# A change to a kernel

A Trainium2 kernel in Tile. Each change is traced through the code before it is run; then its result is given, and at the end why.

## The inputs

From the reference program:

~~~python
D_MODEL = 1024
BATCH = 1
SEQ = 2048
DEPTH = 1
GRID_W = 64
CTX_LEN = 256
HG_DIM = 128
HG_WIDTH = D_MODEL // 2
HG_HEADS = HG_WIDTH // HG_DIM
MLP_WIDTH = D_MODEL - HG_WIDTH
MLP_HEADS = 4
MLP_DIM = MLP_WIDTH // MLP_HEADS
MLP_CHUNK = 128
SCAN_CHUNK = 32
MIX_WIDTH = HG_WIDTH + MLP_WIDTH
PROJ_WIDTH = 5 * HG_WIDTH + 2 * MLP_WIDTH
D_FF = 2816
CONV_W = 3
EPS = 1e-6
kernel_name = "hybrid_hgrn2_gmlp_dit_prefix"
_drawn_inputs = setup_inputs
def setup_inputs(seed: int = 0) -> dict:
    key = jax.random.key(seed)
    ks = jax.random.split(key, 22)
    nrm = jax.random.normal
    L, D, F = DEPTH, D_MODEL, D_FF
    return {
        "x": nrm(ks[0], (BATCH, SEQ, D), jnp.float32),
        "c": nrm(ks[1], (BATCH, D), jnp.float32),
        "ctx": nrm(ks[2], (BATCH, CTX_LEN, D), jnp.float32),
        "c_ctx": nrm(ks[3], (D,), jnp.float32),
        "w_ada": nrm(ks[4], (L, D, 6 * D), jnp.float32) * (0.5 * D ** -0.5),
        "b_ada": nrm(ks[5], (L, 6 * D), jnp.float32) * 0.02,
        "norm_mix": 1.0 + 0.1 * nrm(ks[6], (L, D), jnp.float32),
        "norm_ffn": 1.0 + 0.1 * nrm(ks[7], (L, D), jnp.float32),
        "w_in": nrm(ks[8], (L, D, PROJ_WIDTH), jnp.float32) * D ** -0.5,
        "lb_logits_fwd": nrm(ks[9], (L, HG_WIDTH), jnp.float32),
        "lb_logits_bwd": nrm(ks[10], (L, HG_WIDTH), jnp.float32),
        "hg_norm": 1.0 + 0.1 * nrm(ks[11], (L, HG_WIDTH), jnp.float32),
        "sgu_norm_g": 1.0 + 0.1 * nrm(ks[12], (L, MLP_WIDTH), jnp.float32),
        "sgu_norm_b": 0.02 * nrm(ks[13], (L, MLP_WIDTH), jnp.float32),
        "w_spatial": nrm(ks[14], (L, MLP_HEADS, MLP_CHUNK, MLP_CHUNK), jnp.float32) * MLP_CHUNK ** -0.5,
        "b_spatial": 1.0 + 0.1 * nrm(ks[15], (L, MLP_HEADS, MLP_CHUNK), jnp.float32),
        "w_out": nrm(ks[16], (L, MIX_WIDTH, D), jnp.float32) * MIX_WIDTH ** -0.5,
        "w_up": nrm(ks[17], (L, D, 2 * F), jnp.float32) * D ** -0.5,
        "conv_w": nrm(ks[18], (L, CONV_W, CONV_W, F), jnp.float32) / CONV_W,
        "conv_b": 0.02 * nrm(ks[19], (L, F), jnp.float32),
        "w_down": nrm(ks[20], (L, F, D), jnp.float32) * F ** -0.5,
        "norm_final": 1.0 + 0.1 * nrm(ks[21], (D,), jnp.float32),
    }
def setup_inputs(seed=0):
    import zlib
    import numpy as np
    out = dict(_drawn_inputs(seed))
    spreads = {}
    factors = {'ctx': 200.0,
     'c_ctx': 123.725,
     'hg_norm': 3.737,
     'sgu_norm_g': 3.804,
     'sgu_norm_b': 25.181,
     'b_spatial': 3.641,
     'conv_b': 8.0}
    for name, (base, spread) in spreads.items():
        noise = np.random.default_rng([zlib.crc32(name.encode()), seed]).standard_normal(out[name].shape)
        drawn = base * np.exp(spread * noise) if base else spread * noise
        out[name] = __import__('jax').numpy.asarray(drawn.astype(out[name].dtype))
    for name, factor in factors.items():
        out[name] = (out[name] * factor).astype(out[name].dtype)
    return out
~~~

## The kernel

This version passes the check below. Parts that the changes do not touch are left out, as marked.

~~~python
from contextlib import ExitStack
import numpy as np
import concourse.bass as bass
from concourse import mybir
from concourse.masks import make_identity
from concourse._compat import with_exitstack
F32 = mybir.dt.float32
F32R = mybir.dt.float32r
BF16 = mybir.dt.bfloat16
U8 = mybir.dt.uint8
AF = mybir.ActivationFunctionType
ALU = mybir.AluOpType
PSUM = bass.MemoryType.PSUM
DRAM = bass.MemoryType.DRAM
P = 128
D = 1024
NK = D // P
SEQ = 2048
TH = SEQ // 2
NCH = TH // P
CTX = 256
HW = 512
NH = 4
FF = 2816
NF = FF // P
GW = 64
RH = TH // GW
EPS = 1e-6
LV = [1, 2, 4, 8, 16, 32, 64]
AL = 512
def level_masks():
    i = np.arange(P)
    m = []
    for b in LV:
        same = (i[:, None] // (2 * b)) == (i[None, :] // (2 * b))
        opp = (i[:, None] // b) != (i[None, :] // b)
        m.append(same & opp)
    m.append(np.eye(P, dtype=bool))
    return np.ascontiguousarray(np.stack(m, 1).reshape(P, 8 * P).astype(np.float32))
def view(t, off, dims):
    return bass.AP(t.tensor, t.offset + off, [list(t.ap[0])] + [list(d) for d in dims])
class Tensor:
    def __init__(self, engine):
        self.engine, self.t = engine, 0.0
    def matmul(self, out, lhsT, rhs, **kw):
        n = 1
        for _, count in rhs.ap[1:]:
            n *= count
        self.t += n / 2400 + 0.0135 if rhs.dtype == F32R else 2 * max(0.112, n / 1200 + 0.005)
        return self.engine.matmul(out, lhsT, rhs, **kw)
    def transpose(self, out, in_, identity):
        self.t += 0.109
        return self.engine.transpose(out, in_, identity)
@with_exitstack
def tile_trunk(ctx, tc, x, c, cx, c_ctx, w_ada, b_ada, norm_mix, norm_ffn, w_in, hg_norm, sgu_g, sgu_b,
               w_sp, b_sp, w_out, w_up, conv_w, conv_b, w_down, norm_final, masks, out):
    nc = tc.nc
    V, S, G, T = nc.vector, nc.scalar, nc.gpsimd, Tensor(nc.tensor)
    ld = nc.sync.dma_start
    st = nc.sync.dma_start
    pin = tc.keep_in_program_order
    x = x[0]
    w_ada, w_in, w_out, w_up, w_down = w_ada[0], w_in[0], w_out[0], w_up[0], w_down[0]
    cst = ctx.enter_context(tc.tile_pool(name="cst", bufs=1))
    dr = ctx.enter_context(tc.tile_pool(name="dr", bufs=1, space=DRAM))
    ident = cst.tile([P, P], F32, name="ident")
    make_identity(nc, ident)
    ones = cst.tile([P, P], F32, name="ones")
    G.memset(ones, 1.0)
    vec = cst.tile([P, 50], F32, name="vec")
    taps = cst.tile([P, 9 * NF], F32, name="taps")
    mhalf = cst.tile([P, 8], F32, name="mhalf")
    G.memset(mhalf, -0.5)
    nmix, nffn, hgn, sgg, sgb, cvb = (vec[:, 0:8], vec[:, 8:16], vec[:, 16:20], vec[:, 20:24], vec[:, 24:28], vec[:, 28:50])
    a1 = cst.tile([P, 2, 8], F32, name="a1")
    s1 = cst.tile([P, 2, 8], F32, name="s1")
    a2 = cst.tile([P, 8], F32, name="a2")
    s2 = cst.tile([P, 8], F32, name="s2")
    cs2 = cst.tile([P, 8, 2], F32, name="cs2")
    g_d = dr.tile([2, D], F32, name="g_d")
    oT_d = [dr.tile([P, NK, TH], F32, name=f"oT{hh}") for hh in range(2)]
    xh_d = dr.tile([P, NK, TH], F32, name="xh_d")
    xl_d = dr.tile([P, NK, TH], F32, name="xl_d")
    wo_d = dr.tile([P, NK, 2, D], F32, name="wo_d")
    xn_d = [dr.tile([P, D], F32, name=f"xn{i}") for i in range(2 * NCH)]
    def rstd(pool, ss, n, scale, bias=EPS):
        r = pool.tile([P, 8], F32, tag="rs", name="rs")
        G.tensor_scalar(out=r[:, :n], in0=ss, scalar1=scale, scalar2=bias, op0=ALU.mult, op1=ALU.add)
        r2 = pool.tile([P, 8], F32, tag="rs2", name="rs2")
        G.tensor_tensor(out=r2[:, :n], in0=r[:, :n], in1=mhalf[:, :n], op=ALU.pow)
        return r2
    def split(hi, lo, raw, eng=None, keep=lambda i: i):
        keep(S.copy(hi, raw))
        (eng or G).tensor_sub(lo, raw, hi.bitcast(F32))
    def mm3(ps, lhi, llo, rhi, rlo, first, last):
        T.matmul(ps, lhi, rhi, start=first, stop=False)
        T.matmul(ps, lhi, rlo, start=False, stop=False)
        T.matmul(ps, llo, rhi, start=False, stop=last)
    class Pump:
        def __init__(self):
            self.tasks, self.soon, self.at = [], [], 0.0
        def add(self, g):
            self.tasks.append(g)
        def later(self, fn, wait):
            self.soon.append((T.t + wait, fn))
        def step(self):
            while self.tasks:
                try:
                    wait = next(self.tasks[0])
                except StopIteration:
                    self.tasks.pop(0)
                    continue
                self.at = T.t + wait
                return
        def slot(self):
            due = [fn for at, fn in self.soon if at <= T.t]
            self.soon = [e for e in self.soon if e[0] > T.t]
            for fn in due:
                fn()
            if self.tasks and T.t >= self.at:
                self.step()
        def drain(self):
            while self.tasks:
                self.step()
        def flush(self):
            while self.soon:
                todo, self.soon = self.soon, []
                for _, fn in todo:
                    fn()
    hg_q, bg_q = Pump(), Pump()
    def slot():
        hg_q.slot()
        bg_q.slot()
    es1, esh, esk, esw = ExitStack(), ExitStack(), ExitStack(), ExitStack()
    with es1:
        ps = es1.enter_context(tc.tile_pool(name="ps1", bufs=1, space=PSUM, reuse_waits="tile"))
        p1 = es1.enter_context(tc.tile_pool(name="p1", bufs=1, reuse_waits="tile"))
        pm = es1.enter_context(tc.tile_pool(name="pm", bufs=1, reuse_waits="tile"))
        pk = esk.enter_context(tc.tile_pool(name="pk", bufs=1, side="right", reuse_waits="tile"))
        ph = esh.enter_context(tc.tile_pool(name="ph", bufs=1, side="right", reuse_waits="tile"))
        wa = [p1.tile([P, NK, TH], F32, tag=t, name="wa", align_bytes=AL) for t in ("xl", "xh")]
        wsT = pm.tile([P, NH, P], F32, name="wsT")
        rh = pm.tile([P, NH, P], F32, name="rh")
        msk = pm.tile([P, 8, P], U8, name="msk")
        hf = [pm.tile([P, P], F32, name=f"hf{h}") for h in range(NH)]
        hb = [pm.tile([P, P], F32, name=f"hb{h}") for h in range(NH)]
        tb0 = [pm.tile([P, NCH], F32, name=f"tb0_{h}") for h in range(NH)]
        def bank(tag):
            return ps.tile([P, 512], F32, tag=tag, name=tag, bufs={"pj": 3, "sc": 2, "mi": 3}[tag])
        def raw_tile():
            return p1.tile([P, D], F32, tag="raw", name="raw", bufs=3)
        w_n, w_raw, w_free = [0], {}, [0, 1]
        def load_raw(key):
            raw = raw_tile().rearrange("p (k c) -> p k c", c=P)
            ld(raw, w_in[:, key[0]:key[0] + P].rearrange("(k p) c -> p k c", p=P))
            w_raw[key] = raw
        def split_w(key):
            if key not in w_raw:
                load_raw(key)
            raw, at = w_raw.pop(key), w_free.pop(0)
            hi = p1.tile([P, NK, P], F32R, tag=f"whi{at}", name="whi", align_bytes=AL)
            lo = p1.tile([P, NK, P], F32R, tag=f"wlo{at}", name="wlo", align_bytes=AL)
            w_n[0] += 1
            split(hi, lo, raw, V if w_n[0] < 8 or w_n[0] < 20 and w_n[0] % 2 else G)
            return hi, lo, at
        def x_sums():
            return pm.tile([P, 8], F32, tag="xss", name="xss", bufs=2)
        def x_square(xs, ss, i0=0):
            for i, xt in enumerate(xs):
                jk = pm.tile([P, D], BF16, tag="acc", name="xjk")
                S.activation(jk, xt, AF.Square, accum_out=ss[:, i0 + i:i0 + i + 1])
        def x_scale(xs, ss):
            r = rstd(pm, ss[:, :len(xs)], len(xs), 1.0 / D)
            for i, xt in enumerate(xs):
                V.tensor_scalar(out=xt, in0=xt, scalar1=r[:, i:i + 1], scalar2=None, op0=ALU.mult)
        def x_mod(pt, which, k, hi, lo, n, eng):
            fl = pm.tile([P, 512], F32, tag="sig", name="xfl", bufs=2)
            V.tensor_scalar(out=fl[:, :n], in0=pt, scalar1=a1[:, which, k:k + 1], scalar2=s1[:, which, k:k + 1],
                            op0=ALU.mult, op1=ALU.add)
            split(hi, lo, fl[:, :n], eng)
        def rows_of(src, t0, n):
            return [src[(t0 + i) * P:(t0 + i + 1) * P, :] for i in range(n)]
        cc = pm.tile([P, 2, 8], F32, name="cc")
        ld(cc[:, 0, :], c[0].rearrange("(p k) -> p k", k=8))
        ld(cc[:, 1, :], c_ctx.rearrange("(p k) -> p k", k=8))
        sg = pm.tile([P, 2, 8], F32, name="sg")
        S.activation(sg, cc, AF.Sigmoid)
        V.tensor_mul(cs2.rearrange("p k w -> p w k"), cc, sg)
        wv = w_ada.rearrange("(p k) e -> p k e", k=8)
        wts, rows = {}, {}
        pct = [bank("mi"), bank("mi"), bank("mi"), bank("sc")]
        xc = [raw_tile() for i in range(2)]
        acc = ph.tile([P, 2, 512], F32, tag="S", name="acc")
        G.memset(acc, 0.0)
        def load_ada(g, n):
            for q in range(2):
                t = wa[n // 2][:, 4 * (n % 2) + 2 * q:4 * (n % 2) + 2 * q + 2, :]
                wts[g, q] = t.rearrange("p a (b e) -> p (a b) e", e=512)
                ld(wts[g, q], wv[:, 4 * q:4 * q + 4, g * 512:(g + 1) * 512])
        def load_bias(g, tag):
            rows[g] = pm.tile([2, 512], F32, tag=tag, name="rows", bufs=2 if tag == "ot" else 1)
            ld(rows[g], b_ada[0:1, g * 512:(g + 1) * 512].broadcast_to([2, 512]))
        def ada_rows(g):
            pa = bank("pj")
            for k in range(8):
                T.matmul(pa[:2, :], cs2[:, k, :], wts[g, k // 4][:, k % 4, :], start=(k == 0), stop=(k == 7))
            V.tensor_add(rows[g], rows[g], pa[:2, :])
            pv = bank("pj")
            for j in range(4):
                T.transpose(pv[:, 2 * j:2 * j + 2], rows[g][:, j * P:(j + 1) * P], ident[:2, :2])
            put_ada(g, [pv[:, w:8:2] for w in range(2)])
        def put_ada(g, cols):
            sl = slice(4 * (g % 2), 4 * (g % 2) + 4)
            for w in range(2):
                if g < 2:
                    V.tensor_copy(s1[:, w, sl], cols[w])
                else:
                    V.scalar_tensor_tensor(out=a1[:, w, sl], in0=cols[w], scalar=1.0, in1=nmix[:, sl],
                                           op0=ALU.add, op1=ALU.mult)
        chl = pk.tile([P, NK, CTX], F32R, tag="F", name="ch", align_bytes=AL)
        cll = ph.tile([P, NK, CTX], F32R, tag="Q", name="cl", align_bytes=AL)
        def ctx_mod(k):
            x_mod(pct[k // 2][:, (k % 2) * 256:(k % 2) * 256 + 256], 1, k, chl[:, k, :], cll[:, k, :], CTX,
                  V if k % 2 else G)
        load_ada(2, 0)
        for i in range(2):
            ld(xc[i], cx[0][i * P:(i + 1) * P, :])
        load_bias(2, "ot")
        for w in range(2):
            ld(acc[0:1, w, :], b_ada[0:1, 0:512])
        load_ada(0, 1)
        vr = pm.tile([50, P], F32, tag="gu", name="vr", bufs=2)
        for a, n, r0 in ((norm_mix[0], 8, 0), (norm_ffn[0], 8, 8), (hg_norm[0], 4, 16), (sgu_g[0], 4, 20),
                         (sgu_b[0], 4, 24), (conv_b[0], 22, 28)):
            ld(vr[r0:r0 + n, :], a.rearrange("(r p) -> r p", p=P))
        load_ada(1, 2)
        load_bias(1, "ot")
        load_raw((0, CTX))
        load_ada(3, 3)
        load_bias(3, "acc")
        nxt = {}
        pv = bank("sc")
        T.transpose(pv[:, :50], vr, ident[:50, :50])
        V.tensor_copy(vec, pv[:, :50])
        ada_rows(2)
        ss = x_sums()
        x_square(xc, ss)
        x_scale(xc, ss)
        for k in range(NK):
            for i in range(2):
                o = (k % 2) * 256 + i * P
                T.transpose(pct[k // 2][:, o:o + P], xc[i][:, k * P:(k + 1) * P], ident)
        for k in range(8):
            for w in range(2):
                V.scalar_tensor_tensor(out=acc[:, w, :], in0=wts[0, k // 4][:, k % 4, :], scalar=cs2[:, k, w:w + 1],
                                       in1=acc[:, w, :], op0=ALU.mult, op1=ALU.add)
        nxt[0, CTX] = split_w((0, CTX))
        load_raw((HW, CTX))
        load_raw((2 * HW, CTX))
        xg = [ph.tile([P, D], F32, tag=t, name="xg", bufs=2) for t in ("vt", "vt", "sgt", "sgt")]
        x_rows = [x[i * P:(i + 1) * P, :] for i in range(2 * NCH)]
        for i in range(4):
            ld(xg[i], x_rows[i])
        ada_rows(1)
        pz = bank("pj")
        for w in range(2):
            for j in range(4):
                o = 2 * (4 * w + j)
                T.matmul(pz[:, o:o + 2], acc[:, w, j * P:(j + 1) * P], ones[:, :2], start=True, stop=True)
        put_ada(0, [pz[:, 8 * w:8 * w + 8:2] for w in range(2)])
        for k in range(4):
            ctx_mod(k)
        nxt[HW, CTX] = split_w((HW, CTX))
        ada_rows(3)
        for k in range(4, NK):
            ctx_mod(k)
        xl = p1.tile([P, NK, TH], F32R, tag="xl", name="xl", align_bytes=AL)
        xh = p1.tile([P, NK, TH], F32R, tag="xh", name="xh", align_bytes=AL)
        def x_first(g0, xs):
            for k in range(NK):
                pt = bank("mi")
                for i in range(4):
                    T.transpose(pt[:, i * P:(i + 1) * P], xs[i][:, k * P:(k + 1) * P], ident)
                sl = slice(g0 * P, g0 * P + 512)
                x_mod(pt, 0, k, xh[:, k, sl], xl[:, k, sl], 512, V if k % 2 else G)
                if k % 2:
                    yield 1.6
        done = set()
        def x_start():
            xk = [pk.tile([P, 2, D], F32, tag="K", name="xk", bufs=2, align_bytes=AL) for i in range(2)]
            xs = [xk[i // 2][:, i % 2, :] for i in range(4)]
            ss, ss2 = x_sums(), x_sums()
            for q in range(2):
                x_square(xg[2 * q:2 * q + 2], ss, 2 * q)
                for i in range(2 * q, 2 * q + 2):
                    ld(xs[i], x_rows[4 + i])
                if q:
                    x_scale(xg, ss)
                yield 2.0
            for i, w in enumerate(x_first(0, xg)):
                if i in (1, 2):
                    x_square(xs[2 * i - 2:2 * i], ss2, 2 * i - 2)
                if i == 3:
                    x_scale(xs, ss2)
                yield w
            done.add("x0a")
            yield 3.0
            yield from x_first(4, xs)
        def x_second():
            xk = pk.tile([P, 2, D], F32, tag="K", name="xk2", bufs=2, align_bytes=AL)
            sp = pk.tile([P, 4, 512], F32R, tag="K", name="sp", bufs=2, align_bytes=AL)
            xs = [xk[:, 0, :], xk[:, 1, :]]
            n = 0
            for g in range(0, NCH, 2):
                for i in range(2):
                    ld(xs[i], x_rows[NCH + g + i])
                yield 6.0
                ss = x_sums()
                x_square(xs, ss)
                x_scale(xs, ss)
                yield 6.0
                for k in range(0, NK, 2):
                    pt = bank("mi")
                    for kk in range(2):
                        for i in range(2):
# ... lines 326 to 335 left out
        def misc():
            for l in range(0, 8, 4):
                mf = pm.tile([P, 4, P], F32, tag="gu", name="mf", bufs=2)
# ... lines 339 to 341 left out
            wsr = pm.tile([P, NH, P], F32, tag="nt", name="wsr", bufs=2)
            ld(wsr, w_sp[0].rearrange("h p q -> p h q"))
            bsb = pm.tile([P, NH, P], F32, tag="nt", name="bsb", bufs=2)
# ... lines 345 to 358 left out
        def conv_taps():
            cw = conv_w[0].rearrange("a b (f p) -> (a b f) p", p=P)
            for i in range(2):
                tr = pm.tile([99, P], F32, tag="nt", name="tr", bufs=2)
                ld(tr, cw[i * 99:(i + 1) * 99, :])
                yield 5.0
                pv = bank("mi")
                T.transpose(pv[:, :99], tr, ident[:99, :99])
                V.tensor_copy(taps[:, i * 99:(i + 1) * 99], pv[:, :99])
        def level_update(arr, W, B, tot, kk):
            n = W // (2 * B)
            nb = W // B
            o = view(arr, 0, [[2 * B, n], [W + B, 2], [1, B]])
            if kk:
                t = view(tot, nb + 1, [[2, n], [-(nb + 1), 2], [0, B]])
            else:
                t = view(tot, 1, [[2, n], [nb - 1, 2], [0, B]])
            V.tensor_mul(o, o, t)
        def next_tot(tot, W, B):
            nb = W // B
            od = B in (1, 4, 16, 64)
            t2 = ph.tile([P, 2 * (W // (2 if od else 4))], F32, tag=f"T{int(od)}", name="tot")
            t2 = t2[:, :nb].rearrange("p (d n) -> p d n", d=2)
            V.tensor_mul(t2, tot[:, :, 0::2], tot[:, :, 1::2])
            return t2
        def run_banks(banks, peek=None):
            keys = [(b[0], b[2]) for b in banks]
            tail = [(peek, 512)] if peek is not None else []
            for i, (col, n0, n, sink, pre) in enumerate(banks):
# ... lines 388 to 407 left out
                if keys[i] not in keys[i + 1:]:
                    w_free.append(nxt.pop(keys[i])[2])
        def tile_banks(col, sink, W=TH, pre=None):
            return [(col, n0, min(512, W), sink, pre if n0 == 0 else None) for n0 in range(0, W, 512)]
        def sink_gate(F, K, d_t, d_k):
            def f(n0, n, pj):
                S.activation(F[:, d_t, n0:n0 + n], pj, AF.Sigmoid)
                S.activation(K[:, d_k, n0:n0 + n], pj, AF.Sigmoid, scale=-1.0)
            return f
        def sink_gate_x(F, K, d_t, d_k):
            def f(n0, n, pj):
                S.activation(F[:, d_t, n0:n0 + n], pj, AF.Sigmoid)
                if d_k == 0:
                    o = view(K, n0, [[2, n // 2], [TH + 1, 2]])
                else:
                    o = view(K, n0 + TH, [[2, n // 2], [1 - TH, 2]])
                S.activation(o, pj.rearrange("p (m h) -> p m h", h=2), AF.Sigmoid, scale=-1.0)
            return f
        def level_keys(K, B, tot):
            W, nb = TH, TH // B
            K2 = pk.tile([P, 2, W], F32, tag="K", name="K2", bufs=2, align_bytes=AL)
# ... lines 429 to 445 left out
        def sink_v(vt):
            def f(n0, n, pj):
                vc = pm.tile([P, 512], F32, tag="vv", name="vv", bufs=2)
                S.copy(vc[:, :n], pj)
                def g():
                    pt = bank("mi")
                    for i in range(n // P):
                        T.transpose(pt[:, i * P:(i + 1) * P], vc[:, i * P:(i + 1) * P], ident)
                    S.copy(vt[:, n0:n0 + n], pt[:, :n])
                hg_q.later(g, 2.2)
            return f
        def ctx_state(h, F, K, vt):
# ... lines 458 to 467 left out
            kt = ph.tile([P, 512], F32, tag="on", name="ckt", bufs=2)
# ... lines 469 to 475 left out
            for d, dst in ((0, hf[h]), (1, hb[h])):
                a, b = (0, 1) if d == 0 else (1, 0)
                t = ph.tile([P, P], F32, tag="cdh", name="cdh", bufs=2)
# ... lines 479 to 482 left out
        def need(q, what):
            while what not in done:
                assert q.tasks
                q.step()
        def marked(g, what):
            yield from g
            done.add(what)
        cS = ph.tile([P, 4, CTX], F32, tag="S", name="cS")
        cf = ph.tile([P, NCH + 1, P], F32, tag="fs", name="cf")
        cb = ph.tile([P, NCH + 1, P], F32, tag="bst", name="cb")
# ... lines 493 to 500 left out
            def pre(h=h):
                if h >= 2:
                    need(hg_q, ("ctx", h - 2))
                if h:
                    F, K, vt = sets[(h - 1) % 2]
                    hg_q.add(marked(ctx_state(h - 1, F, K, vt), ("ctx", h - 1)))
# ... lines 507 to 510 left out
        def ctx_last():
            hg_q.add(marked(ctx_state(NH - 1, *sets[1]), ("ctx", NH - 1)))
        qb_d = [dr.tile([P, TH], F32, name=f"qb{h}") for h in range(NH)]
        op_d = [dr.tile([P, TH], F32, name=f"op{h}") for h in range(NH)]
        dh_d = [dr.tile([P, TH], F32, name=f"dh{h}") for h in range(NH)]
        sg_d = [dr.tile([P, TH], F32, name=f"sg{h}") for h in range(NH)]
        def sgu(hh, h):
            z, u = {}, {}
            def both(n0):
                if n0 in z and n0 in u:
                    zt = z.pop(n0)
                    G.tensor_mul(zt, zt, u.pop(n0))
                    st(oT_d[hh][:, 4 + h, n0:n0 + 512], zt)
            def su(n0, n, pj):
                u[n0] = pm.tile([P, 512], F32, tag="gu", name="gu", bufs=2)
                S.activation(u[n0], pj, AF.Gelu)
                both(n0)
            def sv(n0, n, pj):
                gv = pm.tile([P, 512], F32, tag="vv", name="gv", bufs=2)
                S.activation(gv, pj, AF.Gelu)
                def ln():
# ... lines 532 to 534 left out
                    bs = pm.tile([P, 4, 6], F32, tag="bs", name="bs", bufs=2)
                    mv = pm.tile([P, 4, 2], F32, tag="mv", name="mv", bufs=2)
# ... lines 537 to 540 left out
                    nt = pm.tile([P, 512], F32, tag="nt", name="nt", bufs=2)
# ... lines 542 to 544 left out
                    def mix():
                        pz = bank("mi")
                        for i in range(4):
                            T.matmul(pz[:, i * P:(i + 1) * P], nt[:, i * P:(i + 1) * P], wsT[:, h, :],
                                     start=True, stop=True)
                        V.scalar_tensor_tensor(out=nt.rearrange("p (c q) -> p c q", q=P),
                                               in0=pz.rearrange("p (c q) -> p c q", q=P), scalar=sgg[:, h:h + 1],
                                               in1=view(rh, h * P, [[0, 4], [1, P]]), op0=ALU.mult, op1=ALU.add)
                        z[n0] = nt
                        both(n0)
# ... lines 555 to 557 left out
        def o_norm(o):
            ss = ph.tile([P, 4], F32, tag="oss", name="oss", bufs=2)
            for i in range(4):
                jk = ph.tile([P, P], BF16, tag="ojk", name="ojk", bufs=2)
                S.activation(jk, o[:, i * P:(i + 1) * P], AF.Square, accum_out=ss[:, i:i + 1])
            r = rstd(ph, ss, 4, 1.0 / P)
            on = ph.tile([P, 512], F32, tag="on", name="on", bufs=2)
            V.tensor_mul(on.rearrange("p (c q) -> p c q", q=P), o.rearrange("p (c q) -> p c q", q=P),
                         view(r, 0, [[1, 4], [0, P]]))
            return on
        def o_gate(hh, h, g0, on, sg):
            pt = bank("mi")
            for i in range(4):
                T.transpose(pt[:, i * P:(i + 1) * P], on[:, i * P:(i + 1) * P], ident)
            ot = pm.tile([P, 512], F32, tag="ot", name="ot", bufs=2)
            V.scalar_tensor_tensor(out=ot, in0=pt, scalar=hgn[:, h:h + 1], in1=sg[:, g0:g0 + 512],
                                   op0=ALU.mult, op1=ALU.mult)
            st(oT_d[hh][:, h, g0:g0 + 512], ot)
# ... lines 576 to 588 left out
        def hg(hh, h, F, K, qs, vt, sgt):
            kd = ph.tile([P, TH], F32, tag="T1", name="kd")
            G.tensor_add(kd, K[:, 0, :], K[:, 1, :])
            Q = ph.tile([P, 2, TH], F32, tag="Q", name="Q", align_bytes=AL)
# ... lines 593 to 595 left out
            sc = ph.tile([P, NCH, P], F32, tag="S", name="sc")
# ... lines 597 to 605 left out
            for l, B in enumerate(LV):
# ... lines 607 to 619 left out
                K = level_keys(K, B, tot)
# ... lines 621 to 624 left out
            kt = pk.tile([P, 2, TH], F32, tag="K", name="kt", bufs=2, align_bytes=AL)
# ... lines 626 to 636 left out
            fs = ph.tile([P, NCH + 1, P], F32, tag="fs", name="fs")
            bs_ = ph.tile([P, NCH + 1, P], F32, tag="bst", name="bs_")
# ... lines 639 to 658 left out
            for g in range(0, NCH, 4):
# ... lines 660 to 670 left out
                else:
                    ot = pm.tile([P, 512], F32, tag="ot", name="op", bufs=2)
# ... lines 673 to 681 left out
        def wo_load(t):
            ld(t.bitcast(F32), wo_d[:, len(wo)])
            wo.append(t)
        def wo_early(tag):
            wo_load(pk.tile([P, 2, D], F32R, tag=tag, name="wo", bufs=2 if tag == "K" else 1, align_bytes=AL))
        def deferred(h):
            t = ph.tile([P, 2, TH], F32, tag="Q", name="Qb", align_bytes=AL)
            Qb, sgt = t[:, 0, :], t[:, 1, :]
            op = ph.tile([P, TH], F32, tag="S", name="op")
            bs_ = ph.tile([P, NCH + 1, P], F32, tag="bst", name="bs2")
# ... lines 692 to 712 left out
        def ada_block(e):
            col = 2 * D + e * 512
            acc = pm.tile([P, 512], F32, tag="acc", name="acc")
# ... lines 716 to 727 left out
            if e in (0, 1, 6, 7):
                T.matmul(pa[:1, :], ones[:, :1], acc, start=True, stop=True)
                gr = pm.tile([P, 512], F32, tag="ot", name="gr", bufs=2)
# ... lines 731 to 741 left out
        def w_out_ops():
            for k in range(NK):
                for n in range(2):
# ... lines 745 to 750 left out
                    hi = pm.tile([P, 512], F32, tag="acc", name="wo_hi")
# ... lines 752 to 756 left out
        def silu(dst, scale):
            def f(n0, n, pj):
                t = pm.tile([P, 512], F32, tag="sig", name="sig", bufs=2)
                S.activation(t, pj, AF.Sigmoid)
                V.scalar_tensor_tensor(out=dst[:, n0:n0 + n], in0=pj, scalar=scale, in1=t, op0=ALU.mult, op1=ALU.mult)
            return f
        def head(hh, h):
# ... lines 764 to 766 left out
            def pre_v():
                if before[0] >= 0:
                    need(hg_q, (before[0], before[1], "end"))
                t["sgt"] = ph.tile([P, TH], F32, tag="sgt", name="sgt", bufs=2)
                t["vt"] = ph.tile([P, TH], F32, tag="vt", name="vt", bufs=2)
            def pre_q():
                if prev[0] >= 0:
                    need(hg_q, (prev[0], prev[1], "diag"))
                t["qs"] = ph.tile([P, TH], F32, tag="qs", name="qs")
            def pre_g():
                if prev[0] >= 0:
                    need(hg_q, (prev[0], prev[1], "keys"))
                else:
                    need(bg_q, "x1")
                    for e in range(8):
                        bg_q.add(ada_block(e))
                    bg_q.add(w_out_ops())
                    bg_q.add(conv_taps())
                t["F"] = pk.tile([P, 2, TH], F32, tag="F", name="F", align_bytes=AL)
                t["K"] = pk.tile([P, 2, TH], F32, tag="K", name="K", bufs=2, align_bytes=AL)
            def post():
                hg_q.add(marked(hg(hh, h, t["F"], t["K"], t["qs"], t["vt"], t["sgt"]), (hh, h, "end")))
                if hh == 1:
                    hg_q.add(deferred(h))
            front = tile_banks(4 * HW + h * P, lambda: silu(t["sgt"], 1.0), TH, pre_v)
            front += tile_banks(2 * HW + h * P, lambda: sink_v(t["vt"]))
            front += tile_banks(3 * HW + h * P, lambda: silu(t["qs"], float(P) ** -0.5), TH, pre_q)
# ... lines 794 to 796 left out
        def sgu_banks(hh, h):
            t = {}
            def pre():
                need(bg_q, "misc")
                t["s"] = sgu(hh, h)
            cu, cv = 5 * HW + h * P, 6 * HW + h * P
            return tile_banks(cv, lambda: t["s"][1], TH, pre) + tile_banks(cu, lambda: t["s"][0])
        def with_post(banks, post):
            col, n0, n, sink, pre = banks[0]
            def both():
                post()
                if pre is not None:
                    pre()
            return [(col, n0, n, sink, both)] + banks[1:]
# ... lines 811 to 821 left out
        def sgu_part(hh, h, which):
            if (hh, h) not in half_s:
                half_s[hh, h] = sgu_banks(hh, h)
            return half_s[hh, h][:2] if which == "v" else half_s[hh, h][2:]
# ... lines 826 to 852 left out
        def open_wo():
# ... lines 854 to 856 left out
            pw = esw.enter_context(tc.tile_pool(name="pw", bufs=1, side="right", reuse_waits="tile"))
            first_o.append(lambda: pw.tile([P, 2, NK, P], F32R, tag="o", name="o", align_bytes=AL))
            early = len(wo)
            def load():
                raw = raw_tile().rearrange("p (k c) -> p k c", c=P)
                ld(raw, oT_d[0][:, :, 0:P])
                for k in range(early, NK):
                    wo_load(pw.tile([P, 2, D], F32R, name=f"wo{k}", align_bytes=AL))
                yield 17.0
                o = first_o[0]()
                split(o[:, 0], o[:, 1], raw, V, pin)
                first_o.append(o)
                yield 0.0
# ... lines 870 to 872 left out
        def wo_hook():
            if pre0 is not None:
                pre0()
            nxt[seq[-1][0], 512] = split_w((seq[-1][0], 512))
            open_wo()
# ... lines 878 to 882 left out
    pb = ctx.enter_context(tc.tile_pool(name="pb", bufs=1, reuse_waits="tile"))
    px = esx.enter_context(tc.tile_pool(name="px", bufs=1, reuse_waits="tile"))
    ps2 = esp.enter_context(tc.tile_pool(name="ps2", bufs=1, space=PSUM, reuse_waits="tile"))
    NR = 4
    xah = pb.tile([P, NR, 4, 512], F32R, tag="xah", name="xah", align_bytes=AL)
    xal = pb.tile([P, NR - 1, 4, 512], F32R, tag="xal", name="xal", align_bytes=AL)
    def ubank():
        return ps2.tile([P, 512], F32, tag="up", name="up", bufs=4)
    def dbank():
        return ps2.tile([P, 2, 512], F32, tag="dn", name="dn", bufs=2)
    def a_tiles():
        return tuple(px.tile([P, 4, P], F32R, tag=w, name=w, bufs=4, align_bytes=AL) for w in ("Ah", "Al"))
    def v_tile():
        return px.tile([P, TH + GW], F32, tag="cv", name="cv", bufs=3)
    def c_tile():
        return px.tile([P, NK, P], F32R, tag="fl", name="fl", bufs=2, align_bytes=AL)
    def raw_tile2(j):
        return px.tile([P, 4, 2 * P], F32, tag=f"raw{j}", name="raw")
    class Unit:
        def __init__(self, hh, kind, p, slots):
            self.slots = slots
            self.hh, self.kind, self.f = hh, kind, 2 * p
            self.raw, self.A, self.s2 = [], {}, None
        def load_half(self, k):
            col = self.f * P + (FF if self.kind == "g" else 0)
            raw = raw_tile2(self.slots[k])
            ld(raw, w_up[k * 512:(k + 1) * 512, col:col + 2 * P].rearrange("(k p) c -> p k c", p=P))
            self.raw.append(raw)
        def load(self):
            for k in range(2):
                self.load_half(k)
        def prep(self, i):
# ... lines 915 to 918 left out
            if i == 1:
                self.s2 = (c_tile()[:, :4, :].bitcast(F32) if self.slots[0] == 1 else
                           px.tile([P, 4, P], F32, tag="s1", name="s2"))
# ... lines 922 to 940 left out
        at = first[n] if n < 2 else [14 * (n // 2) + 2 * i + 3 * (n % 2) for i in range(7)]
        prods += [(at[i], u, i) for i in range(7)]
    prods = [(u, i) for _, u, i in sorted(prods, key=lambda t: t[0])]
    LOOK = 3
# ... lines 945 to 949 left out
    yd = [dr.tile([P, 2, 7, 4, 512], F32, name=f"yd{hh}") for hh in range(2)]
    def prep(n):
        if n < len(prods):
            prods[n][0].prep(prods[n][1])
            if n in raw_at:
                raw_at[n]()
    with tc.tile_pool(name="po", bufs=1, reuse_waits="tile") as po:
        def second_norm(hh, g0, xs, ss, bank_, first, step):
# ... lines 958 to 962 left out
            for k in range(4):
# ... lines 964 to 977 left out
                hi = px.tile([P, 7, P], F32R, tag="yst", name="yst", bufs=2, align_bytes=AL)
# ... lines 979 to 988 left out
        tiles = [(0, g) for g in range(NCH)] + [(1, g) for g in range(NCH)]
        nt_ = len(tiles)
        def fetch_o(t):
            hh, g = tiles[t]
            raw = raw_tile2(2 * (t % 2 == 0)).rearrange("p a b -> p (a b)").rearrange("p (k c) -> p k c", c=P)
            ld(raw, oT_d[hh][:, :, g * P:(g + 1) * P])
            return raw
        def split_o(t, raw):
            o = po.tile([P, 2, NK, P], F32R, tag="o", name="o", align_bytes=AL) if t % 2 else first_o[0]()
            split(o[:, 0], o[:, 1], raw, V, pin)
            return o
        def fetch_x(t):
            xt = raw_tile2(2 if t == nt_ - 1 else 1 + 2 * (t % 2))
            ld(xt.rearrange("p a b -> p (a b)"), x[t * P:(t + 1) * P, :])
            return xt.rearrange("p a b -> p (a b)")
# ... lines 1004 to 1006 left out
        xs = []
        for t, (hh, g) in enumerate(tiles):
            if g % 2 == 0:
                ss = px.tile([P, 2], F32, tag="ss", name="ss", bufs=2)
# ... lines 1011 to 1045 left out
    gs_d = [dr.tile([P, 2, GW], F32, name=f"gs{f}") for f in range(NF)]
    as_d = [dr.tile([P, GW], F32, name=f"as{f}") for f in range(NF)]
    m_d = [dr.tile([P, SEQ], F32, name=f"m{f}") for f in range(NF)]
    pf = esx.enter_context(tc.tile_pool(name="pf", bufs=1, reuse_waits="tile"))
    B = [[xah[:, i] if i < NR else None, xal[:, i] if i < NR - 1 else None] for i in range(7)]
    far = [(i, w) for i in range(7) for w in range(2) if B[i][w] is None]
    for i, w in far:
        B[i][w] = pf.tile([P, 4, 512], F32R, name=f"y{'hl'[w]}{i}", align_bytes=AL if (i, w) == far[0] else None)
    def load_b(hh, i, w):
        ld(B[i][w].bitcast(F32), yd[hh][:, w, i])
    for i, w in far:
        load_b(0, i, w)
    RW = GW + 2
    gp = [pf.tile([P, RH + 2, RW], F32, name=f"gp{i}") for i in range(4)]
# ... lines 1060 to 1062 left out
    def g_rows(hh, f, n2):
        return view(gp[f % 4], (1 + 2 * n2) * RW + 1, [[4 * RW, 4], [RW, 2], [1, GW]])
    def v_cols(hh, f, n2):
        return view(vals[hh, f], hh * GW + n2 * P, [[2 * P, 4], [1, P]])
    vals, work, tapped = {}, [], set()
    out_v, back = [0], []
    def edge(hh, f):
        e = edges[:, f % 4]
        if hh:
            ld(e[:, 0, :], gs_d[f][:, 1, :])
            ld(e[:, 1, :], as_d[f])
        return e
# ... lines 1075 to 1105 left out
    def conv_step():
        while work:
            for w in work[:2]:
                try:
                    if next(w) != "full":
                        return True
                except StopIteration:
                    work.remove(w)
                    break
            else:
                return False
        return False
    def need(which, key):
        while key not in which:
            if not conv_step():
                back.pop(0)
                out_v[0] -= 1
    def put_m(hh, f):
        vt = vals[hh, f]
        if hh == 0:
            st(m_d[f][:, :TH - GW], vt[:, :TH - GW])
            st(as_d[f], vt[:, TH - GW:TH])
        else:
            st(m_d[f][:, TH - GW:], vt)
        back.append(now[0] + 6)
    def quad(p, kind):
        return p.rearrange("p (j c) -> p j c", c=P) if kind == "a" else p.rearrange("p (j r c) -> p j r c", r=2, c=GW)
    def after(u, i, p):
        hh, f, kind = u.hh, u.f, u.kind
        if i == 0:
            t = pf.tile([P, 2 * 512], F32, tag="keep", name="keep", bufs=2)
# ... lines 1137 to 1145 left out
        c, n2, add = {1: (0, 0, u.u), 4: (1, 1, u.u3), 5: (0, 1, u.u3), 6: (1, 0, u.u)}[i]
# ... lines 1147 to 1172 left out
    NX = NR + NR - 1
    def wd_tile(f):
        if f in (0, NR):
            tag, n = ("xah", NR) if f == 0 else ("xal", NR - 1)
            t = pb.tile([P, n, 2, D], F32R, tag=tag, name="wd_" + tag, align_bytes=AL)
            for i in range(n):
                wd[f + i] = t[:, i, 0, :], t[:, i, 1, :]
        elif f >= NX:
            wd[f] = tuple(pd_.tile([P, D], F32R, name=f"w{w}{f}") for w in "hl")
        return wd[f]
    def load_w(f, raw):
        ld(raw, w_down[f * P:(f + 1) * P, :])
        raws["w", f] = raw
    def load_m(tg, f, raw):
        ld(raw, m_d[f][:, tg * 512:(tg + 1) * 512])
        raws[tg, f] = raw
    def cast_w(f):
        raw = raws.pop(("w", f))
        V.tensor_mul(raw, raw, g2[0])
        split(*wd_tile(f), raw, V)
    def cast_m(tg, f, hi, lo):
        split(hi, lo, raws.pop((tg, f)), V)
        ms[tg, f] = hi, lo
    def down(pds, i, tg, f, halves=(0, 1)):
        m, w = ms[tg, f], wd[f]
        for n in halves:
            mm3(pds[i][:, n, :], m[0][:, i * P:(i + 1) * P], m[1][:, i * P:(i + 1) * P],
                w[0][:, n * 512:(n + 1) * 512], w[1][:, n * 512:(n + 1) * 512], f == 0, f == NF - 1)
# ... lines 1201 to 1205 left out
    NP = len(prods)
# ... lines 1207 to 1211 left out
    for n, (u, i) in enumerate(prods):
# ... lines 1213 to 1217 left out
        hi, lo = u.A[i]
# ... lines 1219 to 1223 left out
        if n == 12:
            edges = px.tile([P, 7, P], F32R, tag="yst", name="edges", bufs=2, align_bytes=AL).bitcast(F32)
# ... lines 1226 to 1245 left out
    ps3 = ctx.enter_context(tc.tile_pool(name="ps3", bufs=1, space=PSUM, reuse_waits="tile"))
    def groups():
        return [ps3.tile([P, 2, 512], F32, tag="dn", name="dn", bufs=4) for i in range(4)]
# ... lines 1249 to 1253 left out
    pd_ = ctx.enter_context(tc.tile_pool(name="pd", bufs=1, reuse_waits="tile"))
    def row_tile():
        return pd_.tile([P, D], F32, tag="xt", name="xt", bufs=3)
    def vec_tile(src):
        t = pd_.tile([P, D], F32, tag="vb", name="vb")
        ld(t, src.broadcast_to([P, D]))
        return t
    seq = [(tg, f) for tg in range(4) for f in range(NF)]
    def load(n):
        if n < len(seq):
            tg, f = seq[n]
            if tg == 0:
                load_w(f, row_tile())
            load_m(tg, f, pd_.tile([P, 512], F32, tag="mr", name="mr", bufs=2))
    def cast(n):
        if n < len(seq):
            tg, f = seq[n]
            if tg == 0:
                cast_w(f)
            cast_m(tg, f, *(pd_.tile([P, 512], F32R, tag=t, name=t, bufs=2) for t in ("mh", "ml")))
    xts = {}
    def residual(ti, halves=None):
        xts[ti] = halves or [row_tile()]
        w = D // len(xts[ti])
        for j, t in enumerate(xts[ti]):
            ld(t, xn_d[ti][:, j * w:j * w + w])
    def finish(ti, pd):
        xt = xts.pop(ti)
        ss = pd_.tile([P, 2], F32, tag="ss", name="ss", bufs=3)
# ... lines 1283 to 1309 left out
    for n in range(3, len(seq)):
        tg, f = seq[n]
        if f == NF - 1 and tg == 3:
            residual(15, [pd_.tile([P, 512], F32, tag="mr", name="mr", bufs=2) for i in range(2)])
# ... lines 1314 to 1354 left out
_INS = ["x", "c", "ctx", "c_ctx", "w_ada", "b_ada", "norm_mix", "norm_ffn", "w_in", "hg_norm", "sgu_norm_g", "sgu_norm_b",
        "w_spatial", "b_spatial", "w_out", "w_up", "conv_w", "conv_b", "w_down", "norm_final"]
def kernel(**inputs):
# ... lines 1358 to 1363 left out
    args = [nc.dram_tensor(n, a.shape, mybir.dt.from_np(a.dtype), kind="ExternalInput").ap() for n, a in arrays.items()]
    out = nc.dram_tensor("out_0_dram", (1, SEQ, D), F32, kind="ExternalOutput").ap()
# ... lines 1366 to 1370 left out
~~~

## The check

Each version is built for the chip and then run in the instruction-level simulator with its race detector on. The run must end, and the outputs must be finite and agree with the reference within bounds. A version can fail by a data race, a semaphore race, a deadlock, NaN or inf, wrong values, a read of memory that it has not written, or a refusal by the build. The simulator fills memory that was never written with NaN and refuses most reads of bytes that still belong to an earlier tile. Tile gives a tile its slot at its first write; tiles of one tag take their slots in the order in which the code first writes them, while other ready work may be reordered; a deadlock over slots is found when the kernel is built. The race detector takes semaphore waits and drains, with what follows from them, as order. Queue order serves between TensorE's matmuls and transposes, except in the row-tile case below; on another engine it does not order a compute instruction's write after an earlier compute instruction's read, whatever the distance. It also counts as data races, when nothing orders them, two engines on one PSUM bank and 32-partition quadrant, reads included; two matmuls from different row tiles of one tiling mode into one bank and quadrant; and two Pool instructions in which different Q7 cores both read or both write the same 16 partitions, the cores being counted from each operand's start partition. A wait on an engine's compute instruction covers its earlier compute instructions. Most reads of SBUF or PSUM bytes last written under another tensor's name are refused, padding included.

## Change 1, to the kernel above

~~~diff
--- before.py
+++ after.py
@@ -154,14 +154,14 @@
             raw = raw_tile().rearrange("p (k c) -> p k c", c=P)
             ld(raw, w_in[:, key[0]:key[0] + P].rearrange("(k p) c -> p k c", p=P))
             w_raw[key] = raw
-        def split_w(key):
+        def split_w(key, eng=None):
             if key not in w_raw:
                 load_raw(key)
             raw, at = w_raw.pop(key), w_free.pop(0)
             hi = p1.tile([P, NK, P], F32R, tag=f"whi{at}", name="whi", align_bytes=AL)
             lo = p1.tile([P, NK, P], F32R, tag=f"wlo{at}", name="wlo", align_bytes=AL)
             w_n[0] += 1
-            split(hi, lo, raw, V if w_n[0] < 8 or w_n[0] < 20 and w_n[0] % 2 else G)
+            split(hi, lo, raw, eng or (V if w_n[0] < 8 or w_n[0] < 20 and w_n[0] % 2 else G))
             return hi, lo, at
         def x_sums():
             return pm.tile([P, 8], F32, tag="xss", name="xss", bufs=2)
@@ -184,31 +184,36 @@
         ld(cc[:, 0, :], c[0].rearrange("(p k) -> p k", k=8))
         ld(cc[:, 1, :], c_ctx.rearrange("(p k) -> p k", k=8))
         sg = pm.tile([P, 2, 8], F32, name="sg")
-        S.activation(sg, cc, AF.Sigmoid)
-        V.tensor_mul(cs2.rearrange("p k w -> p w k"), cc, sg)
         wv = w_ada.rearrange("(p k) e -> p k e", k=8)
-        wts, rows = {}, {}
+        wts, rows, pa, nxt = {}, {}, {}, {}
         pct = [bank("mi"), bank("mi"), bank("mi"), bank("sc")]
         xc = [raw_tile() for i in range(2)]
         acc = ph.tile([P, 2, 512], F32, tag="S", name="acc")
         G.memset(acc, 0.0)
-        def load_ada(g, n):
-            for q in range(2):
-                t = wa[n // 2][:, 4 * (n % 2) + 2 * q:4 * (n % 2) + 2 * q + 2, :]
+        def load_ada(g, qs=(0, 1)):
+            for q in (qs,) if isinstance(qs, int) else qs:
+                t = wa[g // 2][:, 4 * (g % 2) + 2 * q:4 * (g % 2) + 2 * q + 2, :]
                 wts[g, q] = t.rearrange("p a (b e) -> p (a b) e", e=512)
                 ld(wts[g, q], wv[:, 4 * q:4 * q + 4, g * 512:(g + 1) * 512])
         def load_bias(g, tag):
             rows[g] = pm.tile([2, 512], F32, tag=tag, name="rows", bufs=2 if tag == "ot" else 1)
             ld(rows[g], b_ada[0:1, g * 512:(g + 1) * 512].broadcast_to([2, 512]))
-        def ada_rows(g):
-            pa = bank("pj")
-            for k in range(8):
-                T.matmul(pa[:2, :], cs2[:, k, :], wts[g, k // 4][:, k % 4, :], start=(k == 0), stop=(k == 7))
-            V.tensor_add(rows[g], rows[g], pa[:2, :])
+        def ada_products(g, q):
+            if q == 0:
+                pa[g] = bank("pj")
+            for k in range(4 * q, 4 * q + 4):
+                T.matmul(pa[g][:2, :], cs2[:, k, :], wts[g, q][:, k % 4, :], start=(k == 0), stop=(k == 7))
+        def ada_columns(g):
+            V.tensor_add(rows[g], rows[g], pa.pop(g)[:2, :])
             pv = bank("pj")
             for j in range(4):
                 T.transpose(pv[:, 2 * j:2 * j + 2], rows[g][:, j * P:(j + 1) * P], ident[:2, :2])
             put_ada(g, [pv[:, w:8:2] for w in range(2)])
+        def ada_sums(k0, k1):
+            for k in range(k0, k1):
+                for w in range(2):
+                    V.scalar_tensor_tensor(out=acc[:, w, :], in0=wts[1, k // 4][:, k % 4, :], scalar=cs2[:, k, w:w + 1],
+                                           in1=acc[:, w, :], op0=ALU.mult, op1=ALU.add)
         def put_ada(g, cols):
             sl = slice(4 * (g % 2), 4 * (g % 2) + 4)
             for w in range(2):
@@ -219,61 +224,70 @@
                                            op0=ALU.add, op1=ALU.mult)
         chl = pk.tile([P, NK, CTX], F32R, tag="F", name="ch", align_bytes=AL)
         cll = ph.tile([P, NK, CTX], F32R, tag="Q", name="cl", align_bytes=AL)
-        def ctx_mod(k):
-            x_mod(pct[k // 2][:, (k % 2) * 256:(k % 2) * 256 + 256], 1, k, chl[:, k, :], cll[:, k, :], CTX,
-                  V if k % 2 else G)
-        load_ada(2, 0)
-        for i in range(2):
-            ld(xc[i], cx[0][i * P:(i + 1) * P, :])
-        load_bias(2, "ot")
-        for w in range(2):
-            ld(acc[0:1, w, :], b_ada[0:1, 0:512])
-        load_ada(0, 1)
-        vr = pm.tile([50, P], F32, tag="gu", name="vr", bufs=2)
-        for a, n, r0 in ((norm_mix[0], 8, 0), (norm_ffn[0], 8, 8), (hg_norm[0], 4, 16), (sgu_g[0], 4, 20),
-                         (sgu_b[0], 4, 24), (conv_b[0], 22, 28)):
-            ld(vr[r0:r0 + n, :], a.rearrange("(r p) -> r p", p=P))
-        load_ada(1, 2)
-        load_bias(1, "ot")
-        load_raw((0, CTX))
-        load_ada(3, 3)
-        load_bias(3, "acc")
-        nxt = {}
-        pv = bank("sc")
-        T.transpose(pv[:, :50], vr, ident[:50, :50])
-        V.tensor_copy(vec, pv[:, :50])
-        ada_rows(2)
-        ss = x_sums()
-        x_square(xc, ss)
-        x_scale(xc, ss)
-        for k in range(NK):
-            for i in range(2):
-                o = (k % 2) * 256 + i * P
-                T.transpose(pct[k // 2][:, o:o + P], xc[i][:, k * P:(k + 1) * P], ident)
-        for k in range(8):
-            for w in range(2):
-                V.scalar_tensor_tensor(out=acc[:, w, :], in0=wts[0, k // 4][:, k % 4, :], scalar=cs2[:, k, w:w + 1],
-                                       in1=acc[:, w, :], op0=ALU.mult, op1=ALU.add)
-        nxt[0, CTX] = split_w((0, CTX))
-        load_raw((HW, CTX))
-        load_raw((2 * HW, CTX))
+        def ctx_mod(k, eng):
+            x_mod(pct[k // 2][:, (k % 2) * 256:(k % 2) * 256 + 256], 1, k, chl[:, k, :], cll[:, k, :], CTX, eng)
         xg = [ph.tile([P, D], F32, tag=t, name="xg", bufs=2) for t in ("vt", "vt", "sgt", "sgt")]
         x_rows = [x[i * P:(i + 1) * P, :] for i in range(2 * NCH)]
-        for i in range(4):
-            ld(xg[i], x_rows[i])
-        ada_rows(1)
-        pz = bank("pj")
-        for w in range(2):
-            for j in range(4):
-                o = 2 * (4 * w + j)
-                T.matmul(pz[:, o:o + 2], acc[:, w, j * P:(j + 1) * P], ones[:, :2], start=True, stop=True)
-        put_ada(0, [pz[:, 8 * w:8 * w + 8:2] for w in range(2)])
-        for k in range(4):
-            ctx_mod(k)
-        nxt[HW, CTX] = split_w((HW, CTX))
-        ada_rows(3)
-        for k in range(4, NK):
-            ctx_mod(k)
+        with tc.manual_schedule():
+            load_ada(2)
+            for i in range(2):
+                ld(xc[i], cx[0][i * P:(i + 1) * P, :])
+            vr = pm.tile([50, P], F32, tag="gu", name="vr", bufs=2)
+            for a, n, r0 in ((norm_mix[0], 8, 0), (norm_ffn[0], 8, 8), (hg_norm[0], 4, 16), (sgu_g[0], 4, 20),
+                             (sgu_b[0], 4, 24), (conv_b[0], 22, 28)):
+                S.dma_start(vr[r0:r0 + n, :], a.rearrange("(r p) -> r p", p=P))
+            load_bias(2, "ot")
+            for q in range(2):
+                load_ada(0, q)
+                load_ada(1, q)
+            load_bias(0, "ot")
+            for w in range(2):
+                ld(acc[0:1, w, :], b_ada[0:1, 512:1024])
+            load_bias(3, "acc")
+            load_ada(3)
+            load_raw((0, CTX))
+            S.activation(sg, cc, AF.Sigmoid)
+            V.tensor_mul(cs2.rearrange("p k w -> p w k"), cc, sg)
+            ss = x_sums()
+            x_square(xc, ss)
+            ada_products(2, 0)
+            pv = bank("sc")
+            T.transpose(pv[:, :50], vr, ident[:50, :50])
+            V.tensor_copy(vec, pv[:, :50])
+            ada_products(2, 1)
+            ada_columns(2)
+            x_scale(xc, ss)
+            ada_sums(0, 4)
+            ada_products(0, 0)
+            for k in range(NK):
+                for i in range(2):
+                    o = (k % 2) * 256 + i * P
+                    T.transpose(pct[k // 2][:, o:o + P], xc[i][:, k * P:(k + 1) * P], ident)
+            load_raw((HW, CTX))
+            ada_products(0, 1)
+            ada_columns(0)
+            ada_sums(4, 5)
+            for k in range(4):
+                ctx_mod(k, G)
+                if k == 1:
+                    ada_sums(5, 6)
+            ada_products(3, 0)
+            load_raw((2 * HW, CTX))
+            for i in range(4):
+                ld(xg[i], x_rows[i])
+            ada_sums(6, 8)
+            nxt[0, CTX] = split_w((0, CTX), G)
+            ada_products(3, 1)
+            pz = bank("pj")
+            for w in range(2):
+                for j in range(4):
+                    o = 2 * (4 * w + j)
+                    T.matmul(pz[:, o:o + 2], acc[:, w, j * P:(j + 1) * P], ones[:, :2], start=True, stop=True)
+            ada_columns(3)
+            put_ada(1, [pz[:, 8 * w:8 * w + 8:2] for w in range(2)])
+            for k in range(4, NK):
+                ctx_mod(k, V)
+            nxt[HW, CTX] = split_w((HW, CTX), V)
         xl = p1.tile([P, NK, TH], F32R, tag="xl", name="xl", align_bytes=AL)
         xh = p1.tile([P, NK, TH], F32R, tag="xh", name="xh", align_bytes=AL)
         def x_first(g0, xs):
~~~

### Trace

1. Hunks in the diff's order.
 a. `split_w(key, eng=None)`: the engine of the low-part subtraction can be passed in. Tags `raw`, `whi{at}`, `wlo{at}`.
 b. The sigmoid and the `cs2` product move down. `nxt` and `pa` become dicts made early.
 c. `load_ada(g, qs)` places weight group g at `wa[g // 2]`, half `g % 2`. This uses tags `xl` and `xh`.
 d. `ada_rows` splits into `ada_products` and `ada_columns` (tag `pj`, 3 banks). `ada_sums` now reads `wts[1, ...]` into `acc`.
 e. `ctx_mod` takes its engine as an argument.
 f. The start-up sequence goes under `with tc.manual_schedule():` in a new order. The six `vr` loads go to the Scalar queue. Groups 0 and 1 swap methods. `load_bias(0, "ot")` replaces `load_bias(1, "ot")`. `load_bias(3, "acc")` stays.

2. Group placement. `load_ada(0, 0)` takes `wa[0][:, 0:2]`, `load_ada(0, 1)` takes `[:, 2:4]`, `load_ada(1, 0)` takes `[:, 4:6]` and `load_ada(1, 1)` takes `[:, 6:8]`. Groups 2 and 3 fill `wa[1]` likewise. Each piece is 2 x 1024 = 4 x 512 columns, so `"p a (b e) -> p (a b) e"` gives index k % 4 in 0..3. No overlap: 8 pieces cover 16 rows of 1024. `qs` as an int becomes a one-element tuple. Closed by the slice arithmetic.

3. Are the values of groups 0 and 1 right after the swap? `acc[0:1, w, :]` gets `b_ada[0:1, 512:1024]`, the bias of group 1, and `ada_sums` uses `wts[1, k // 4]`. The calls are (0,4), (4,5), (5,6), (6,8), so k = 0..7 occurs once each. The ones matmul sums over partitions, and `put_ada(1, ...)` writes `s1[:, w, 4:8]`. Group 0 takes `rows[0]` with bias 0:512 and writes `s1[:, w, 0:4]`. For k < 4, `ctx_mod` needs `s1` columns 0..3 and `a1` columns 0..3; those come from `ada_columns(0)` and `ada_columns(2)`, both earlier. For k = 4..7 it needs `put_ada(1)` and `ada_columns(3)`, both earlier. The values agree.

4. Accumulation chains. `ada_products(g, 0)` starts at k = 0 with `start=True`, and `ada_products(g, 1)` ends at k = 7 with `stop=True`. Between the halves of group 0, other matmuls are transposes into `pct` banks. Between the halves of group 2, the transpose goes to `sc`. Between the halves of group 3 nothing on the Tensor engine writes the bank of `pa[3]`. The Trainium skill (PSUM) says that a `first_mm` clears a whole bank's bits on its quadrants; each chain has its own bank, so its bits survive.

5. Do the `pj` banks suffice in program order? First writes are pa2, pv2, pa0, pv0, pa3, pz, pv3 on 3 banks. pv0 is the fourth and needs pa2's bank, read last by the add in `ada_columns(2)`, earlier. pa3 needs pv2's bank, read last in `put_ada(2)`, earlier. pz needs pa0's bank, freed by the add in `ada_columns(0)`, earlier. pv3 needs pv0's bank, freed by `put_ada(0)`, earlier. No wait points forward here.

6. Tag `sc`, 2 banks: the `vr` transpose target is written first, and `pct[3]` second. Tag `mi`: three `pct` banks. Nothing else in the block asks for either, so both fit.

7. Tag `raw`, 3 slots: `xc[0]`, `xc[1]`, then `load_raw((0, CTX))`. `load_raw((HW, CTX))` is the fourth; it needs the slot of an `xc`, last read by the `pct` transposes, which stand above it. `load_raw((2 * HW, CTX))` needs the next one, also freed by those transposes. No forward wait. `w_free` gives 0 and then 1 to the two `split_w` calls.

8. Tag `ot`, 2 slots: `rows[2]` and `rows[0]`, one each. Tag `gu`: `vr` alone in the block. Tag `sig`, 2 slots: the `xfl` tiles, each consumed by its own split. These close at once.

9. Tag `acc` in `pm` remains, with one slot. `load_bias(3, "acc")` makes
 `rows[g] = pm.tile([2, 512], F32, tag=tag, name="rows", bufs=2 if tag == "ot" else 1)` and writes it by `ld`. `x_square` makes
 `jk = pm.tile([P, D], BF16, tag="acc", name="xjk")` in the same pool, whose `bufs` is 1. In the new order `load_bias(3, "acc")` stands before `x_square(xc, ss)`. So `rows[3]` takes the slot first, and the first `jk` has to wait until `rows[3]` is released. (The other `acc`, of `ph`, has tag `S` and is not concerned.)

10. When is `rows[3]` released? Its later accesses are `V.tensor_add(rows[g], rows[g], ...)` and the four transposes of `rows[g]` in `ada_columns(3)`. That call stands near the end of the block, after `x_square`, `x_scale`, the `pct` transposes, four `ctx_mod` calls and the first `split_w`.

11. Can `ada_columns(3)` run without the blocked `jk`? By data alone it can: it needs `cs2`, `wts[3, ...]`, the bias and `pj` banks. In the old code the order was the same (`load_bias(3, "acc")` before `x_square`), but there ready work could be moved ahead: `ada_rows(2)`, the sums, `ada_rows(1)`, `pz` and `ada_rows(3)` do not read `ss`, so `rows[3]` could be freed before `jk` was written. That resolves why the passing order lives with one slot.

12. Does the new block leave that freedom? `with tc.manual_schedule():` wraps the whole sequence, and by its name holds the instructions in the written order. On Vector, `x_scale(xc, ss)` precedes the `tensor_add` of `ada_columns(3)`. `x_scale` reads `rstd`'s result from Pool, which reads `ss`, which `S.activation(jk, xt, AF.Square, accum_out=...)` writes on Scalar. That activation waits for the `acc` slot. The slot waits for Vector's later `tensor_add` and for Tensor's later transposes; on Tensor the `pct` transposes of the scaled `xc` stand before them too. The cycle is Scalar `jk` -> release of `rows[3]` -> Vector add of group 3 -> Vector `x_scale` -> Pool `rstd` -> Scalar `jk`. With the written order held on each engine, no engine steps around its head.

13. Could another first-write order save it? By data the bias load depends on nothing but the slot, and tiles of one tag get first writes in code order, so `rows[3]` precedes `jk`. Even if only each engine's own order were kept, step 12's cycle stands, since beside the data dependencies and the wait for the slot it uses only per-engine order plus tag order.

14. The rest, briefly. `S.dma_start` into `vr` is a plain HWDGE load into SBUF, legal from the Scalar queue. `G` as subtractor in `split_w` and `ctx_mod` touches SBUF only (`fl`, `raw`, `hi`, `lo`); PSUM is read by Vector in `x_mod`. `sg` is written before its read by Vector. These close.

15. Weighing: layout, values and banks hold. The one fault is the single `acc` slot, held by `rows[3]` across `x_square` with the order now fixed; it blocks the build's slot assignment before anything runs. The remaining doubt is how strictly `manual_schedule` binds. The forecast is a deadlock over slots.

Verdict before the run: it deadlocks (chance of passing: 10 in 100).

### Result

The version deadlocked.

~~~text
DeadlockException: Deadlock detected!
Tile xjk_180 (needed by I-181, InstActivation from kernel.py::171) is waiting for a slot of tag 'acc' of pool 'pm' (bufs=1); all of that tag's slots are held by rows_171.
Tile raw_239 (needed by I-240, InstDMACopy from kernel.py::155) is waiting for a slot of tag 'raw' (without tag= or offset=, a tile's tag is its name) of pool 'p1' (bufs=3); all of that tag's slots are held by raw_138, raw_139, raw_175.
Tile xk2_969 (needed by I-971, InstDMACopy from kernel.py::330) is waiting for a slot of tag 'K' of pool 'pk' (bufs=2); all of that tag's slots are held by xk_384, xk_385.
If the tiles on a line above must be live at the same time, raise bufs= for their tag or give some of them another tag.
  line 1380, in kernel: with _tile.TileContext(nc) as tc:
~~~

## Trying a fix

Steps 9 to 12 found it: `xjk_180` waits for the one `acc` slot, which `rows_171` holds until `ada_columns(3)`. `raw_239` and `xk2_969` stall behind it. `rows[3]` needs a free slot; `gu`, with two and only `vr` inside, keeps its load early.

~~~diff
--- before.py
+++ after.py
@@ -197,5 +197,5 @@
                 ld(wts[g, q], wv[:, 4 * q:4 * q + 4, g * 512:(g + 1) * 512])
         def load_bias(g, tag):
-            rows[g] = pm.tile([2, 512], F32, tag=tag, name="rows", bufs=2 if tag == "ot" else 1)
+            rows[g] = pm.tile([2, 512], F32, tag=tag, name="rows", bufs=2)
             ld(rows[g], b_ada[0:1, g * 512:(g + 1) * 512].broadcast_to([2, 512]))
         def ada_products(g, q):
@@ -244,5 +244,5 @@
             for w in range(2):
                 ld(acc[0:1, w, :], b_ada[0:1, 512:1024])
-            load_bias(3, "acc")
+            load_bias(3, "gu")
             load_ada(3)
             load_raw((0, CTX))
~~~

`rows[3]` takes the second `gu` slot, so `x_square` finds `acc` free and the `xc` slots can be released. The row of 512 floats is no wider than the `gu` tiles `mf` and `gu`, so no space is added. Later `gu` tiles wait only for `vec` and `ada_columns(3)`. The remaining risk is a second fault in the fixed order or a race that the deadlock hid; the walked bank and slot orders show none. Chance of passing: 85 in 100.

The patched version passed the check.

The pass confirms that the single `acc` slot stopped the build. Simulator and race detector found nothing else; the patched version was not run on a chip. The patch cures the fault and keeps the new order. It holds a `gu` slot until `ada_columns(3)`. "Later `gu` tiles wait only for `vec`" misnames one release: `vr` ends with `T.transpose(pv[:, :50], vr, ident[:50, :50])`. Moving the bias load behind `x_square(xc, ss)` is another place to mend, not run.

## Why change 1 failed

The rule that decides: tiles of one tag are first written in code order, and a tile keeps its slot until its last use. With one slot, that use must be able to run before the next tile's first write. The order of first writes comes from the check's text; the message names the tile that holds the slot. In the passing kernel, ready work that does not read `ss` could likely run ahead and free the slot; the order fixed by `manual_schedule` took that freedom away.

On a chip. The build stops while the instructions are being ordered, so no program exists and nothing reaches a chip.

The trace in hindsight. Steps 9 to 12 decided it, and they hold. Recounted: eight `wts` pieces, seven first writes on three `pj` banks, three `raw` slots.

Step 7 found "No forward wait" for `raw`. The message lists a `raw` tile waiting all the same, which fits as a consequence, since the transposes that release the `xc` slots never run. The patched version, which leaves the `raw` lines alone, bears this out.

Step 12 guessed the binding of `manual_schedule` from its name; the deadlock supports this. Step 11's account of the passing order is an inference; the passing run agrees with it. No left-out line was needed.

To carry over. When a sequence is put under a fixed order, check each tag in it that has fewer slots than tiles: if every slot is held by a tile whose last use, by data or by the fixed order, must follow work on a later tile of that tag that has no slot yet, the build deadlocks.
